# A change to a kernel

A Trainium2 kernel in raw Bass. Each change is traced through the code before it is run; then its result is given, and at the end why.

## The inputs

From the reference program:

~~~python
D_MODEL = 1024
BATCH = 1
SEQ = 256
DEPTH = 2
CHUNK = 64
N_META = 16
N_PAD = CHUNK - N_META
N_MIXERS = 2
RMS_EPS = 1e-6
L2_EPS = 1e-6
GDN_QK_HEADS = 8
GDN_V_HEADS = 16
GDN_HEAD_DIM = 128
GDN_CONV = 4
GDN_KEY_DIM = GDN_QK_HEADS * GDN_HEAD_DIM
GDN_VAL_DIM = GDN_V_HEADS * GDN_HEAD_DIM
GDN_QKV_DIM = 2 * GDN_KEY_DIM + GDN_VAL_DIM
GDN_IN = GDN_QKV_DIM + GDN_VAL_DIM + 2 * GDN_V_HEADS
ML_HEADS = 4
ML_QK_DIM = 128
ML_V_DIM = 256
ML_GATE_CAP = 15.0
ML_QK_TOT = ML_HEADS * ML_QK_DIM
ML_V_TOT = ML_HEADS * ML_V_DIM
ML_IN = 2 * ML_QK_TOT + 2 * ML_V_TOT + 2 * ML_HEADS
FFN_DIM = 2816
FFN_CONV = 3
N_GDN_LAYERS = (DEPTH + 1) // 2
N_ML_LAYERS = DEPTH // 2
CONV_WIDTH = 512
CONV_K = 3
SWA_HEADS = 8
SWA_KV_HEADS = 2
SWA_HEAD_DIM = 64
WINDOW = 128
SWA_BLOCK = 128
GLA_HEADS = 4
GLA_DK = 64
GLA_DV = 128
GLA_GATE_RANK = 16
GLA_GATE_TAU = 16.0
GLA_CHUNK = 64
MLA_HEADS = 4
MLA_Q_RANK = 256
MLA_KV_RANK = 128
MLA_NOPE = 64
MLA_ROPE = 32
MLA_V = 128
MLA_BLOCK = 128
def setup_inputs(seed=0):
    out = dict(first_inputs(seed))
    for name, value in second_inputs(seed + 1).items():
        if name != "x":
            out[name + "_2"] = value
    return out
def setup_inputs(seed=0):
    import zlib
    import numpy as np
    out = dict(_drawn_inputs(seed))
    spreads = {}
    factors = {'ev_sinks_2': 8.0,
     'od_gla_w_gate_2': 3.784,
     'od_gla_b_gate_2': 8.0,
     'od_gla_norm_g_2': 8.0,
     'od_mla_q_norm_g_2': 8.0,
     'od_mla_kv_norm_g_2': 8.0}
    for name, (base, spread) in spreads.items():
        noise = np.random.default_rng([zlib.crc32(name.encode()), seed]).standard_normal(out[name].shape)
        drawn = base * np.exp(spread * noise) if base else spread * noise
        out[name] = __import__('jax').numpy.asarray(drawn.astype(out[name].dtype))
    for name, factor in factors.items():
        out[name] = (out[name] * factor).astype(out[name].dtype)
    return out
~~~

## The kernel

This version passes the check below. Parts that the changes do not touch are left out, as marked.

~~~python
from contextlib import ExitStack
import numpy as np
import concourse.bass as bass
from concourse import mybir
from concourse.alu_op_type import AluOpType as ALU
F32 = mybir.dt.float32
F32R = mybir.dt.float32r
ACT = mybir.ActivationFunctionType
AX = mybir.AxisListType.X
P = 128
D = 1024
KC = D // P
N_META, SEQ = 16, 256
T1 = N_META + SEQ
# ... lines 15 to 24 left out
MH, MV = 4, 256
# ... lines 26 to 36 left out
WORK = 6720
# ... lines 38 to 46 left out
    def mark(self, name):
        self.seen += 1
        base, turns = self.loop or (0, 1)
        self.table[name] = (base, self.seen, turns)
        return self.sem, 1
    def repeat(self, turns):
        return _Repeat(self, turns)
    def at(self, name, i=None):
        if not self.counted and name not in self.table:
            return self.sem, 1
        base, seen, turns = self.table[name]
        per_turn = self.table.get(("per turn", base), 0)
        if i is None:
            return self.sem, base + (turns - 1) * per_turn + seen
        return self.sem, i * per_turn + (base + seen)
# ... lines 62 to 221 left out
    last = np.concatenate([a["ln_ffn_g_2"][1], a["ln_ffn_b_2"][1]])[None]
# ... lines 223 to 227 left out
def build(nc, stream, params, consts, mla, last_in, hs_in, out, table):
    ctx = ExitStack()
    def sb(name, shape):
        return ctx.enter_context(nc.sbuf_tensor(name, shape, F32))
    def sem(name):
        return ctx.enter_context(nc.semaphore(name))
    def shared(name, shape, other, other_shape):
        with nc.sbuf_tensor(name, shape, F32) as first:
            pass
        return first, ctx.enter_context(nc.sbuf_tensor(other, other_shape, F32R))
# ... lines 238 to 245 left out
    sq, sqr = shared("sq", [P, KC, T1], "sqr", [P, KC, T1])
    rs, rsr = shared("rs", [P, 2, T1], "rsr", [P, 2, T1])
    egr = ctx.enter_context(nc.sbuf_tensor("egr", [P, T1], F32R))
    pickr = ctx.enter_context(nc.sbuf_tensor("pickr", [P, 16], F32R))
# ... lines 250 to 257 left out
    work = sb("work", [P, WORK])
# ... lines 259 to 262 left out
    def cn(name, rows=P, lo=0, cols=None):
        a, b = CAT[name]
        return con[0:rows, a + lo:a + lo + cols if cols else b]
    ones, ident = cn("ones"), cn("ident")
# ... lines 267 to 284 left out
    def S(phase, engine):
        key = f"{phase}_{engine}"
        if key not in steps:
            steps[key] = Steps(sem(key), table, key)
        return steps[key]
# ... lines 290 to 330 left out
    def split_lo(dve, n, i=0):
        s = n % SLOTS
        dve.wait_ge(hi_split, i * 8 + splits(n))
        nc.vector.tensor_tensor(wlo[:, s, :], raw[:, s, :], whi[:, s, :].bitcast(F32), ALU.subtract).then_inc(block_split, 1)
# ... lines 335 to 356 left out
    def pe_tiles(pe, phase, g0, name, count=None, meanwhile=lambda k: None, behind=None):
# ... lines 358 to 362 left out
        for k in range(KC + 1 if phase != "gdn_in" else 0):
            if k < KC:
                w = slice(k * P, (k + 1) * P)
                pe.wait_ge(*S("norm", "act").at(f"{name}_hi{k}"))
# ... lines 367 to 373 left out
            if k:
                meanwhile(k - 1)
                w = slice((k - 1) * P, k * P)
                pe.wait_ge(*S("norm", "dve").at(f"{name}_lo{k - 1}"))
# ... lines 378 to 408 left out
    FIRST_TOKEN = {"ml_out": N_META - CONV_HALO, "up1": N_META - CONV_HALO, "down1": N_META}
# ... lines 410 to 429 left out
        def rows(k, i=None, ms=range(8), done=True):
# ... lines 431 to 471 left out
    def first_pe(pe, name, g):
        own, w = head_v[:, 0:P], pv("gdn_gates", 0, KC * GROWS).rearrange("p (k n) -> p k n", k=KC)
        pe.wait_ge(*S("init", "pool").at("ones"))
# ... lines 475 to 489 left out
    def native_pe(pe, phase, g0, name):
# ... lines 491 to 497 left out
        pe.wait_ge(*S("norm", "dve").at(f"{name}_lo{KC - 1}"))
    def first_act(act, name, g):
        for m in range(KC):
            act.wait_ge(hs_loaded[2 * m // KC], 16)
            nc.scalar.activation(sq[:, m, :], hs[:, m, :], ACT.Square).then_inc(*S("norm", "act").mark(f"{name}_{m}"))
# ... lines 503 to 509 left out
    def first_dve(dve, name, row):
# ... lines 511 to 514 left out
        for m in range(UNSCALED_ACT, KC):
            nc.vector.tensor_scalar(mix[:, m, :], hs[:, m, :], pv("norm_w", row * KC + m), None, ALU.mult).then_inc(*S("norm", "dve").mark(f"{name}_p{m}"))
# ... lines 517 to 522 left out
        for m in range(KC):
            dve.wait_ge(*S("norm", "act").at(f"{name}_hi{m}"))
            nc.vector.tensor_tensor(xs[:, KC + m, :], y[:, m, :], xs[:, m, :].bitcast(F32), ALU.subtract
                                    ).then_inc(*S("norm", "dve").mark(f"{name}_lo{m}"))
# ... lines 527 to 533 left out
    def pre_act_hi(act, name):
        for m in range(KC):
            act.wait_ge(*S("norm", "dve").at(f"{name}_x{m}"))
            nc.scalar.activation(xs[:, m, :], y[:, m, :], ACT.Copy).then_inc(*S("norm", "act").mark(f"{name}_hi{m}"))
    def mix_act(act, name, src, n, ready):
        ready(act)
        for k in range(n):
            nc.scalar.activation(hf[:, k, 0:src(k).shape[1]], src(k), ACT.Copy).then_inc(*S("norm", "act").mark(f"{name}_hi{k}"))
    def mix_dve(dve, name, src, n, ready):
        ready(dve)
        for k in range(n):
            T = src(k).shape[1]
            dve.wait_ge(*S("norm", "act").at(f"{name}_hi{k}"))
            nc.vector.tensor_tensor(hf[:, n + k, 0:T], src(k), hf[:, k, 0:T].bitcast(F32), ALU.subtract
                                    ).then_inc(*S("norm", "dve").mark(f"{name}_lo{k}"))
# ... lines 549 to 571 left out
    def post_act(act, name, g, phase):
        lo = POST_FIRST[name]
        for m in range(KC):
            wide_done(act, phase, m)
            nc.scalar.activation(sq[:, m, lo:T1], bank[(g - 8 + m) % 8][:, lo:T1], ACT.Square).then_inc(*S("norm", "act").mark(f"{name}_{m}"))
# ... lines 577 to 581 left out
    def post_dve(dve, name, g, row, split):
        v, lo = S("norm", "dve"), POST_FIRST[name]
        def scaled(m):
            dve.wait_ge(*S("norm", "act").at(f"{name}_{m}"))
            nc.vector.tensor_scalar(y[:, m, lo:T1], bank[(g - 8 + m) % 8][:, lo:T1], pv("norm_w", row * KC + m), None, ALU.mult).then_inc(bank_free, 1)
        scaled(0)
        for m in range(1, FIRST_SUM):
# ... lines 589 to 591 left out
            nc.vector.tensor_tensor(sq[:, 0, lo:T1], sq[:, 0, lo:T1], sq[:, m, lo:T1], ALU.add).then_inc(*v.mark(f"{name}_sum{m}"))
# ... lines 593 to 597 left out
    def add_y(dve, name, m):
        v, t = S("norm", "dve"), slice(POST_FIRST[name], T1)
        g, row = banked[name]
# ... lines 601 to 608 left out
        nc.vector.tensor_tensor(hs[:, m, t], hs[:, m, t], y[:, m, t], ALU.add).then_inc(*v.mark(f"{name}_h{m}"))
    def pair_sum(dve, name, m, T, lo=0):
        v = S("norm", "dve")
        dve.wait_ge(*S("norm", "act").at(f"{name}_{m}"))
        nc.vector.tensor_tensor(sq[:, m, lo:T], sq[:, m - 1, lo:T], sq[:, m, lo:T], ALU.add).then_inc(*v.mark(f"{name}_pair{m}"))
    def four_sum(dve, name, m, T, lo=0):
        v = S("norm", "dve")
        if m % 4 == 3:
            dve.wait_ge(*v.at(f"{name}_pair{m}"))
            nc.vector.tensor_tensor(sq[:, m, lo:T], sq[:, m - 2, lo:T], sq[:, m, lo:T], ALU.add).then_inc(*v.mark(f"{name}_four{m}"))
    def eight_sum(dve, name, T, lo=0):
        v = S("norm", "dve")
        dve.wait_ge(*v.at(f"{name}_four{KC - 1}"))
        nc.vector.tensor_tensor(sq[:, KC - 1, lo:T], sq[:, 3, lo:T], sq[:, KC - 1, lo:T], ALU.add).then_inc(*v.mark(f"{name}_eight"))
# ... lines 623 to 634 left out
    def next_dve(dve, post, name, row, phase):
        t = slice(PRE_FIRST[name], T1)
        def lo(m):
            dve.wait_ge(*S("norm", "act").at(f"{name}_hi{m}"))
            nc.vector.scalar_tensor_tensor(xs[:, KC + m, t], hs[:, m, t], pv("norm_w", row * KC + m), xs[:, m, t].bitcast(F32),
                                           ALU.mult, ALU.subtract).then_inc(*S("norm", "dve").mark(f"{name}_lo{m}"))
# ... lines 641 to 653 left out
    def next_act(act, post, name, row, g, phase):
        t = slice(PRE_FIRST[name], T1)
        split_hi(act, fourth(phase))
        for m in range(KC):
            act.wait_ge(*S("norm", "dve").at(f"{post}_h{m}"))
            nc.scalar.activation(xs[:, m, t], hs[:, m, t], ACT.Copy, scale=pv("norm_w", row * KC + m)).then_inc(*S("norm", "act").mark(f"{name}_hi{m}"))
            nc.scalar.activation(sq[:, m, t], hs[:, m, t], ACT.Square).then_inc(*S("norm", "act").mark(f"{name}_{m}"))
# ... lines 661 to 664 left out
    def last_dve(dve, post, name):
        def lo(m):
            dve.wait_ge(*S("norm", "act").at(f"{name}_hi{m}"))
            nc.vector.tensor_tensor(xs[:, KC + m, 0:T2], X(m), xs[:, m, 0:T2].bitcast(F32), ALU.subtract
                                    ).then_inc(*S("norm", "dve").mark(f"{name}_lo{m}"))
# ... lines 670 to 675 left out
    def last_act(act, post, name):
        for m in range(KC):
            act.wait_ge(*S("norm", "dve").at(f"{post}_h{m}"))
            nc.scalar.activation(xs[:, m, 0:T2], X(m), ACT.Copy).then_inc(*S("norm", "act").mark(f"{name}_hi{m}"))
# ... lines 680 to 783 left out
    def ffn_dve(dve, f, g0):
        st, a_, b0 = S("ffn", "dve"), S("ffn", "act"), FIRST_BLOCK[f"up{f}"]
        T = T1 if f < 2 else T2
        dve.wait_ge(*S("norm", "act").at(f"pre{2 * f + 1}_scale" if f < 2 else f"ln{2 * f - 4}v_scale"))
        def pair(j, i, base):
# ... lines 789 to 809 left out
            else:
# ... lines 811 to 818 left out
                nc.vector.scalar_tensor_tensor(cv[:, t % 8 + 1, 0:T2], tiles[1][0][:, 0:T2], w_bias[:, 2 * j + 1:2 * j + 2], cv[:, t % 8, 0:T2],
                                               ALU.add, ALU.mult).then_inc(bank_free, 2)
# ... lines 821 to 825 left out
    def ffn_pool(pool, f, g0):
        st, t = S("ffn", "pool"), slice(FFN_OUT[f], T1 if f < 2 else T2)
        def pair(j, i, base):
# ... lines 829 to 842 left out
            nc.gpsimd.tensor_tensor(lo, h, hi.bitcast(F32), ALU.subtract).then_inc(conv_taken, 2)
# ... lines 844 to 859 left out
    at = lambda ap, c: ap[:, CHUNKS[c][0]:CHUNKS[c][0] + CHUNKS[c][1]]
# ... lines 861 to 900 left out
    g_row, rk_r = rsr[0:GROWS, 0, :], rsr[0:GROWS, 1, :]
# ... lines 902 to 905 left out
    pick = lambda t: pickr[:, t:t + 1].to_broadcast([P, P])
    g_all, rk_all = rsr[:, 0, :], rsr[:, 1, :]
    ssq_all = work[:, 6400:6400 + T1]
# ... lines 909 to 915 left out
    def gdn_gates_act(act):
        g, a_ = G["gdn_g"], S("gdn", "act")
        A = nc.scalar.activation
        rows = lambda name: pv(name, rows=GROWS)
# ... lines 920 to 928 left out
        A(identr[:, :], ident, ACT.Copy).then_inc(*a_.mark("identr"))
        A(negr[:, :], cn("neg_chunk"), ACT.Copy).then_inc(*a_.mark("negr"))
        A(pickr[:, :], cn("pick"), ACT.Copy).then_inc(*a_.mark("pickr"))
        A(stripr[:, :], cn("strip"), ACT.Copy).then_inc(*a_.mark("stripr"))
    def gdn_gates_dve(dve):
        v, a_ = S("gdn", "dve"), S("gdn", "act")
        dve.wait_ge(*a_.at("softplus"))
        nc.vector.scalar_tensor_tensor(row_t, row_x, 0.0, row_t, ALU.max, ALU.add).then_inc(*v.mark("sp"))
        dve.wait_ge(*v.at("sp"))
        nc.vector.tensor_scalar(row_t, row_t, pv("gdn_a_log", rows=GROWS), -1.0, ALU.mult, ALU.mult).then_inc(*v.mark("rows"))
    def gdn_squares_pool(pool):
        pl, c0 = S("gdn", "pool"), CONV0["gdn_in"]
        pool.wait_ge(*S("gin", "dve").at(f"u{NATIVE - 1}"))
        nc.gpsimd.memset(rsr[:, :, :].bitcast(F32), 0.0).then_inc(*pl.mark("clear_rows"))
        nc.gpsimd.memset(egr[:, :].bitcast(F32), 0.0).then_inc(*pl.mark("clear_eg"))
        nc.gpsimd.memset(tabs[:, 0:GROWS], 0.0).then_inc(*pl.mark("clear_tok"))
        nc.gpsimd.memset(ssq_all, 0.0).then_inc(*pl.mark("clear_ssq"))
        for t in range(2 * GK):
            pool.wait_ge(conv_taken, 8 + c0 + t + 1)
            dst = (mix, sq)[t // GK][:, t % GK, :]
            nc.gpsimd.tensor_tensor(dst, big[:, t, :], big[:, t, :], ALU.mult).then_inc(*pl.mark(f"sq{t}"))
            pool.wait_ge(*pl.at(f"sq{t}"))
            nc.gpsimd.tensor_copy(sq_hi(t), dst).then_inc(*pl.mark(f"sq_hi{t}"))
            pool.wait_ge(*pl.at(f"sq_hi{t}"))
            nc.gpsimd.tensor_tensor(sq_lo(t), dst, sq_hi(t).bitcast(F32), ALU.subtract).then_inc(*pl.mark(f"sq_lo{t}"))
# ... lines 954 to 1004 left out
    def gdn_pe(pe):
        m, v, a_, pl = S("gdn", "pe"), S("gdn", "dve"), S("gdn", "act"), S("gdn", "pool")
# ... lines 1007 to 1010 left out
        for c in range(NCH):
            last = tr(bank[6][:, c * GROWS:(c + 1) * GROWS], row_t[:, first(c)], ident[0:GROWS, 0:GROWS])
# ... lines 1013 to 1024 left out
        for c, (lo, n) in enumerate(CHUNKS):
            mm(bank[1][0:GROWS, lo:lo + n], tok[:, c, :], upto[:, 0:n], start=True, stop=True)
            mm(bank[6][:, 144 + c * GV:160 + c * GV], upto, tok[:, c, 0:GV], start=True, stop=True)
            last = mm(bank[6][:, 192 + c * GV:208 + c * GV], ones, tok[:, c, 0:GV], start=True, stop=True)
# ... lines 1029 to 1048 left out
        def transposed0(l):
            pe.wait_ge(*(v.at(f"U0_{l - 1}") if l else pl.at("cU")))
            for g in range(2):
                last = tr(bank[2][:, 256 + g * P:384 + g * P], U0[:, g * P:(g + 1) * P], ident)
# ... lines 1053 to 1063 left out
        def v_tokens(g):
# ... lines 1065 to 1069 left out
            for a in range(2):
                for c in (1, 2):
                    last = tr(bank[KB[g % 2]][:, a * 256 + (c - 1) * P:a * 256 + c * P], at(big[:, 16 + 2 * g + a, :], c), ident)
            last.then_inc(*m.mark(f"vt{g}"))
        for k in range(GK):
# ... lines 1075 to 1096 left out
            tr(bank[5][:, 0:P], at(kn, 1), ident).then_inc(*m.mark(f"kt{k}"))
# ... lines 1098 to 1114 left out
            if k == 4:
                z_pe(pe, 1)
                pe.wait_ge(*a_.at("cD"))
                tr(bank[2][:, 256:384], kn0, ident).then_inc(*m.mark("ckst"))
            if k == 5:
                pe.wait_ge(*a_.at("kst"))
                pe.wait_ge(*pl.at("v0"))
                for g in range(2):
                    last = tr(bank[2][:, 256 + g * P:384 + g * P], v0[:, g * P:(g + 1) * P], ident)
# ... lines 1124 to 1222 left out
        def prior(n):
# ... lines 1224 to 1232 left out
            if c == 1:
# ... lines 1234 to 1237 left out
                for a in range(2):
                    last = mm(bank[7][:, 256 * a:256 * a + 256], pick(2 * k + a), egr[:, FULL], start=True, stop=True)
# ... lines 1240 to 1277 left out
        def squares(g, heads):
            for h in heads:
                pe.wait_ge(*a_.at(f"sq{h}"))
                last = mm(bank[7][0:GROWS, 0:T1], strip(h), o_sq[h % 7], start=False, stop=(h % 8 == 7))
                last.then_inc(*m.mark(f"ss{h}"))
# ... lines 1283 to 1288 left out
        row = lambda h: gdn_row_pe(pe, h)
        for n in range(NSTEP + 2):
            if n < NSTEP:
                prior(n)
            for h in ROWS_FIRST.get(n, ()):
                row(h)
# ... lines 1295 to 1305 left out
            for h in ROWS_LAST.get(n, ()):
                row(h)
# ... lines 1308 to 1313 left out
        v, a_ = S("gdn", "dve"), S("gdn", "act")
        pe.wait_ge(*v.at(f"ro{h // 8}"))
        read = {0: v.at("S11"), 5: v.at("d14"), 6: v.at("d15"), 8: a_.at("ln1")}
# ... lines 1317 to 1323 left out
        v, a_ = S("gdn", "dve"), S("gdn", "act")
        pe.wait_ge(*{2: a_.at("v14"), 3: a_.at("v15"), 4: v.at("o14"), 5: v.at("o15"), 6: v.at("f7"), 7: v.at("f14"),
                     0: v.at("f15"), 1: v.at("f13")}[b])
    def gdn_act(act):
        m, v, a_, pl = S("gdn", "pe"), S("gdn", "dve"), S("gdn", "act"), S("gdn", "pool")
# ... lines 1329 to 1348 left out
        A(egr[0:GROWS, :], eg_row, ACT.Copy).then_inc(*a_.mark("eg_hi"))
# ... lines 1350 to 1450 left out
        def row_scale(g):
            ro = (g_row, rk_r)[g]
            act.wait_ge(*m.at(f"ss{8 * g + 7}"))
# ... lines 1454 to 1460 left out
        def square(h):
            if h > 6:
                act.wait_ge(*m.at(f"ss{h - 7}"))
            A(o_sq[h % 7], big[:, 16 + h, :], ACT.Square).then_inc(*a_.mark(f"sq{h}"))
# ... lines 1465 to 1500 left out
    def gdn_dve(dve):
        m, v, a_, pl = S("gdn", "pe"), S("gdn", "dve"), S("gdn", "act"), S("gdn", "pool")
        tt, ts, stt = nc.vector.tensor_tensor, nc.vector.tensor_scalar, nc.vector.scalar_tensor_tensor
        dve.wait_ge(*a_.at("rk_hi"))
        tt(rk_r[32:48], rk_row[32:48], rk_r[32:48].bitcast(F32), ALU.subtract).then_inc(*v.mark("rk"))
# ... lines 1506 to 1511 left out
        tt(g_row[32:48], bank[1][32:48, 0:T1], g_row[32:48].bitcast(F32), ALU.subtract).then_inc(*v.mark("g_row"))
# ... lines 1513 to 1516 left out
        tt(by_c(bias), tok[:, :, GV:2 * GV], by_c(G_tok), ALU.subtract).then_inc(*v.mark("bias"))
        dve.wait_ge(*v.at("bias"))
        tt(el, bank[6][:, 192:240], bias, ALU.add).then_inc(*v.mark("ela"))
        tt(c_tmp.rearrange("p (t k g) -> p t k g", t=2, g=2), bank[6][:, 240:272].rearrange("p (t k g) -> p t k g", t=2, g=2),
           cn("khead").unsqueeze(1).unsqueeze(3).to_broadcast([P, 2, GK, 2]), ALU.mult).then_inc(*v.mark("c_tmp"))
# ... lines 1522 to 1526 left out
        tt(egr[32:48, :], eg_row[32:48], egr[32:48, :].bitcast(F32), ALU.subtract).then_inc(*v.mark("eg"))
# ... lines 1528 to 1532 left out
        def above0(l):
            dve.wait_ge(*m.at(f"cY{l}"))
            tt(U0, U0, bank[2][:, CB], ALU.subtract).then_inc(*v.mark(f"U0_{l}"))
# ... lines 1536 to 1551 left out
        for i in range(31, 0, -1):
# ... lines 1553 to 1558 left out
            tt(u_lane[:, 0:i, i:32], u_lane[:, 0:i, i:32], t, ALU.subtract).then_inc(*v.mark(f"u{i}"))
# ... lines 1560 to 1597 left out
        for n in range(NSTEP + 3):
            if n < NSTEP:
# ... lines 1600 to 1603 left out
                for a in range(2):
                    h = 2 * k + a
                    stt(d_buf[n % 3][:, a * P:(a + 1) * P], bank[n % 2][:, a * P:(a + 1) * P], col(eG, c, h), at(big[:, 16 + h, :], c),
                        ALU.mult, ALU.add).then_inc(*v.mark(f"d{n}" if a else f"d{n}a"))
# ... lines 1608 to 1621 left out
            if 2 <= n < NSTEP + 2:
# ... lines 1623 to 1626 left out
                if c == 1:
                    dve.wait_ge(*m.at(f"s{n - 2}"))
                    for a in range(2):
                        h = 2 * k + a
                        stt(state[:, h, :], state[:, h, :], col(gt, 1, h), bank[6][:, a * P:(a + 1) * P],
                            ALU.mult, ALU.add).then_inc(*v.mark(f"S{n - 2}" if a else f"S{n - 2}a"))
            if n in (5, 7, 9):
                split_lo(dve, FIRST_BLOCK["gdn_out"] + n // 2 - 2)
            if n == 13:
                dve.wait_ge(*a_.at("ro0"))
                tt(g_row[32:48], o_row[32:48], g_row[32:48].bitcast(F32), ALU.subtract).then_inc(*v.mark("ro0"))
# ... lines 1638 to 1642 left out
        tt(rk_r[32:48], o_row[32:48], rk_r[32:48].bitcast(F32), ALU.subtract).then_inc(*v.mark("ro1"))
# ... lines 1644 to 1650 left out
    def gdn_lo(dve, k):
        dve.wait_ge(*S("norm", "act").at(f"gdn_hi{k}"))
        nc.vector.tensor_tensor(hf[:, 16 + k, :], big[:, 32 + k, :], hf[:, k, :].bitcast(F32), ALU.subtract).then_inc(*S("norm", "dve").mark(f"gdn_lo{k}"))
# ... lines 1654 to 1658 left out
    def gdn_pool(pool):
        m, v, a_, pl = S("gdn", "pe"), S("gdn", "dve"), S("gdn", "act"), S("gdn", "pool")
        tt = nc.gpsimd.tensor_tensor
# ... lines 1662 to 1672 left out
        for g in range(2):
            tt(later_g[:, g * P:(g + 1) * P], cn("later"), st[:, g:g + 1].to_broadcast([P, P]), ALU.mult).then_inc(*pl.mark(f"later{g}"))
        for k in range(GK):
# ... lines 1676 to 1682 left out
            if k == 4:
# ... lines 1684 to 1692 left out
                tt(pairs_of(U0, P), over(ident, 2), pairs_of(U0, P), ALU.subtract).then_inc(*pl.mark("cU"))
# ... lines 1694 to 1701 left out
                    pool.wait_ge(*a_.at("o0"))
                    pool.wait_ge(*v.at(f"o{n}"))
                    tt(big[:, 32 + h, :], big[:, 32 + h, :], big[:, 16 + h, :], ALU.mult).then_inc(*pl.mark(f"x{h}"))
    JB = ((0, 128), (128, 128), (256, 16))
    Q0 = FIRST_TOKEN["ml_out"]
    QLO = tuple(max(lo, Q0) for lo, _ in JB)
    OFF = (0, T1 - Q0, T1 - Q0 + 144)
    LAST, WIDE = OFF[2], OFF[2] + 16
# ... lines 1710 to 1715 stand in the diff
    rden = work[:, 3360 + Q0:3632]
    vt = work[:, 3640:4408].rearrange("p (b d) -> p b d", b=3)
    n_sq = [work[:, 5176 + s * T1 + Q0:5176 + (s + 1) * T1] for s in range(2)]
    d_sq = work[:, 6424 + Q0:6424 + T1]
    ML_FIRST = 13
    _b = lambda n: bank[(G["ml_in"] + n) % 8]
    ML_A, ML_B, ML_C, ML_D, ML_E, ML_F = (_b(n) for n in (5, 6, 7, 10, 11, 12))
    ml_bank = lambda t: _b(t) if t < ML_FIRST else _b(8 + (t - ML_FIRST) % 2)
    VB = [(ML_D, ML_E)] + [(ML_A, ML_B)] * (MH - 1)
    def ml_gates_act(act, split):
        g, s, v = G["ml_in"], S("ml", "act"), S("ml", "dve")
# ... lines 1727 to 1729 left out
        A(i_row, bank[g % 8][0:MH, 0:T1], ACT.Copy).then_inc(*s.mark("row_i"))
        A(f_row, bank[g % 8][32:32 + MH, 0:T1], ACT.Copy).then_inc(bank_free, 1)
        act.wait_ge(*v.at("row_f"))
        A(f_row, f_row, ACT.Identity, bias=pv("ml_fb", rows=MH)).then_inc(*s.mark("fb"))
        A(i_row, i_row, ACT.Identity, bias=pv("ml_ib", rows=MH)).then_inc(*s.mark("ib"))
# ... lines 1735 to 1746 left out
    def ml_product(dve, t):
        s = S("ml", "dve")
# ... lines 1749 to 1755 left out
    def ml_gates_dve(dve):
        s, a_ = S("ml", "dve"), S("ml", "act")
        ts, stt, tt = nc.vector.tensor_scalar, nc.vector.scalar_tensor_tensor, nc.vector.tensor_tensor
        dve.wait_ge(*S("norm", "act").at("pre2_scale"))
        dve.wait_ge(*S("ml", "pool").at("clear"))
        dve.wait_ge(bank_free, 8 + G["ml_in"] + 1)
        tt(i_row, i_row, rs[0:MH, 0, :], ALU.mult).then_inc(*s.mark("row_i"))
        tt(f_row, f_row, rs[0:MH, 0, :], ALU.mult).then_inc(*s.mark("row_f"))
# ... lines 1764 to 1769 left out
        tt(f_row, f_row, s_row, ALU.subtract).then_inc(*s.mark("logf"))
        ml_tile_dve(dve, 4)
        dve.wait_ge(*s.at("logf"))
        nc.vector.tensor_tensor_scan(bsum_row, f_row, f_row, 0.0, ALU.add, ALU.min).then_inc(*s.mark("bsum"))
        dve.wait_ge(*a_.at("i"))
        dve.wait_ge(*s.at("bsum"))
        stt(c_row, i_row, GATE_CAP, bsum_row, ALU.mult, ALU.subtract).then_inc(*s.mark("c"))
        ml_tile_dve(dve, 5)
        dve.wait_ge(*s.at("c"))
        nc.vector.tensor_tensor_scan(cmax_row, c_row, c_row, NEG, ALU.max, ALU.max).then_inc(*s.mark("cmax"))
        ml_tile_dve(dve, 6)
        dve.wait_ge(*s.at("cmax"))
# ... lines 1782 to 1787 stand in the diff
        o = big[:, ML_TILES[t - 1], asked(t)]
        nc.scalar.activation(o, o, ACT.Sigmoid).then_inc(*a_.mark(f"og{t}"))
    def ml_in_act(act):
        b0 = FIRST_BLOCK["ml_in"]
        ml_gates_act(act, lambda t: split_hi(act, b0 + t + TAIL))
        for t in range(4, 6):
            split_hi(act, b0 + t + TAIL)
        nc.scalar.preload_act_table_set(SIGMOID)
        for t in range(1, 5):
            ml_sigmoid(act, t)
# ... lines 1798 to 1803 stand in the diff
        if t < ML_FIRST + 2:
            pe.wait_ge(bank_free, 8 + G["ml_in"] + t - ML_FIRST + 9)
        else:
            pe.wait_ge(*S("ml", "dve").at(f"tile{t - 2}"))
        for k in range(KC):
            last = three(ml_bank(t)[:, asked(t)], n % SLOTS, k, xs[:, k, asked(t)], xs[:, KC + k, asked(t)], k == 0, k == KC - 1)
        last.then_inc(block_used, 1)
    def ml_tokens_pe(pe):
        m, v = S("ml", "pe"), S("ml", "dve")
        pe.wait_ge(*v.at("m"))
        pe.wait_ge(bank_free, 8 + G["ml_in"] + 8)
        for b, (lo, n) in enumerate(JB):
            last = nc.tensor.transpose(ML_C[0:n, 4 * b:4 * b + 4], c_row[:, lo:lo + n], ident[0:MH, 0:MH])
        last.then_inc(*m.mark("ctok"))
    def ml_weights_pe(pe, h):
# ... lines 1819 to 1827 stand in the diff
        last.then_inc(*m.mark(f"S{h}"))
    def ml_values_pe(pe, h):
        m, v, a_ = S("ml", "pe"), S("ml", "dve"), S("ml", "act")
        if h:
            pe.wait_ge(*v.at(f"Z{h - 1}"))
            pe.wait_ge(*a_.at(f"em{h - 1}"))
        if h == 0:
            pe.wait_ge(bank_free, 8 + G["ml_in"] + 12)
# ... lines 1836 to 1838 left out
        for d in range(2):
            for b, (lo, n) in enumerate(JB):
                last = nc.tensor.transpose(VB[h][d][0:n, b * P:(b + 1) * P], big[:, 8 + 2 * h + d, lo:lo + n], ident)
            last.then_inc(*m.mark(f"vt{h}{d}"))
    def ml_outputs_pe(pe, h):
        m, v, a_, pl = S("ml", "pe"), S("ml", "dve"), S("ml", "act"), S("ml", "pool")
# ... lines 1845 to 1847 left out
        if h:
            pe.wait_ge(*v.at(f"w{h - 1}1"))
        pe.wait_ge(*pl.at(f"P{h}"))
        for d in range(3):
            for b, lo in enumerate(QLO):
                w = ones if d == 2 else vt[:, b, d * P:(d + 1) * P]
                last = nc.tensor.matmul((ML_D, ML_E, ML_F)[d][:, lo:T1], w, pbuf[h % 2][:, OFF[b]:OFF[b] + T1 - lo], start=(b == 0), stop=(b == 2))
            last.then_inc(*m.mark(f"n{h}{d}"))
# ... lines 1856 to 1864 stand in the diff
        ml_tile_pe(pe, 13)
        ml_values_pe(pe, 0)
        ml_tile_pe(pe, 14)
        for h in range(MH):
            ml_outputs_pe(pe, h)
            if h + 1 < MH:
                ml_values_pe(pe, h + 1)
            ml_tile_pe(pe, 15 + 3 * h)
            if h + 1 < MH:
                ml_weights_pe(pe, h + 1)
            ml_norm_pe(pe, h)
            if h + 1 < MH:
                ml_tile_pe(pe, 16 + 3 * h)
                ml_tile_pe(pe, 17 + 3 * h)
    def ml_banks_read(pe, b):
        v = S("ml", "dve")
# ... lines 1881 to 1887 left out
    def ml_act(act):
        m, v, a_ = S("ml", "pe"), S("ml", "dve"), S("ml", "act")
        A = nc.scalar.activation
        step = lambda t: split_hi(act, FIRST_BLOCK["ml_in"] + t + TAIL)
        def weights(h):
# ... lines 1893 to 1895 left out
            A(em[h % 2], ML_B[:, Q0:T1], ACT.Exp, scale=-2.0).then_inc(*a_.mark(f"em{h}"))
# ... lines 1897 to 1905 left out
        def squares(h):
            for d in range(2):
                act.wait_ge(*m.at(f"n{h}{d}"))
                if h:
                    act.wait_ge(*m.at(f"ss{h - 1}"))
                A(n_sq[d], (ML_D, ML_E)[d][:, Q0:T1], ACT.Square).then_inc(*a_.mark(f"sq{h}{d}"))
# ... lines 1912 to 1914 left out
            A(d_sq, ML_F[:, Q0:T1], ACT.Square).then_inc(*a_.mark(f"ds{h}"))
# ... lines 1916 to 1920 left out
        def high(h):
            for k in (2 * h, 2 * h + 1):
                act.wait_ge(*v.at(f"o{k // 2}{k % 2}"))
                A(hf[:, ML_HALF + k, Q0:T1], mix[:, k, Q0:T1], ACT.Copy).then_inc(*S("norm", "act").mark(f"ml_hi{k}"))
# ... lines 1925 to 1928 left out
        for h in range(MH):
            squares(h)
            if h + 1 < MH:
# ... lines 1932 to 1934 left out
            if h + 1 < MH:
                weights(h + 1)
            scale(h)
            if h + 1 < MH:
# ... lines 1939 to 1947 left out
    def ml_dve(dve):
        m, v, a_ = S("ml", "pe"), S("ml", "dve"), S("ml", "act")
        ts, stt, tt = nc.vector.tensor_scalar, nc.vector.scalar_tensor_tensor, nc.vector.tensor_tensor
        def weights(h):
            dve.wait_ge(*m.at(f"rows{h}"))
            if h:
                dve.wait_ge(*v.at(f"P{h - 1}"))
            for b, (lo, n) in enumerate(JB):
                ts(zbuf[0:n, OFF[b]:OFF[b] + T1 - QLO[b]], ML_A[0:n, QLO[b]:T1], work[0:n, 2180 + 4 * b + h:2181 + 4 * b + h], 0.0,
                   ALU.subtract, ALU.max).then_inc(*v.mark(f"Z{h}" if b == 2 else f"Z{h}{b}"))
        def masked(h):
            dve.wait_ge(*m.at(f"S{h}"))
            dve.wait_ge(*a_.at(f"E{h}"))
            if h > 1:
# ... lines 1962 to 1967 stand in the diff
            tt(d_sq, d_sq, em[h % 2], ALU.max).then_inc(*v.mark(f"max{h}"))
        def total(h):
            dve.wait_ge(*m.at(f"ss{h}"))
            dve.wait_ge(*v.at(f"max{h}"))
            if h:
                dve.wait_ge(*v.at(f"w{h - 1}1"))
            stt(rden, d_sq, RMS_EPS * MV, ML_F[:, Q0:T1], ALU.mult, ALU.add).then_inc(*v.mark(f"t{h}"))
        def scaled(h):
            dve.wait_ge(*a_.at(f"rs{h}"))
            for d in range(2):
                stt(mix[:, 2 * h + d, Q0:T1], (ML_D, ML_E)[d][:, Q0:T1], pv("ml_norm", 2 * h + d), rden, ALU.mult, ALU.mult).then_inc(*v.mark(f"w{h}{d}"))
        def gated(h):
            for d in range(2):
# ... lines 1981 to 1984 left out
                tt(mix[:, k, Q0:T1], mix[:, k, Q0:T1], big[:, 16 + k, Q0:T1], ALU.mult).then_inc(*v.mark(f"o{h}{d}"))
        def low(h):
            for k in (2 * h, 2 * h + 1):
                dve.wait_ge(*S("norm", "act").at(f"ml_hi{k}"))
                tt(hf[:, ML_HALF + 8 + k, Q0:T1], mix[:, k, Q0:T1], hf[:, ML_HALF + k, Q0:T1].bitcast(F32), ALU.subtract
                   ).then_inc(*S("norm", "dve").mark(f"ml_lo{k}"))
        dve.wait_ge(*m.at("ctok"))
        nc.vector.tensor_copy(c_tok[:, 0:8], ML_C[:, 0:8]).then_inc(*v.mark("ctoka"))
        nc.vector.tensor_copy(c_tok[0:16, 8:12], ML_C[0:16, 8:12]).then_inc(*v.mark("ctok"))
        dve.wait_ge(*v.at("ctok"))
        weights(0)
        ml_tile_dve(dve, 12)
        masked(0)
# ... lines 1998 to 2003 stand in the diff
                weights(h + 1)
            total(h)
            if h + 1 < MH:
                masked(h + 1)
            scaled(h)
            if h + 1 < MH:
                ml_tile_dve(dve, 16 + 3 * h)
                if h < 2:
                    gated(h)
                else:
                    low(h - 1)
                if h == 1:
                    low(0)
                ml_tile_dve(dve, 17 + 3 * h)
        for h in (2, 3):
            gated(h)
# ... lines 2020 to 2026 stand in the diff
        for h in range(MH):
            pool.wait_ge(*v.at(f"P{h}"))
            for b, (lo, n) in enumerate(JB):
                d = QLO[b] - lo
                o = pbuf[h % 2][0:n, OFF[b]:OFF[b] + n - d]
                nc.gpsimd.tensor_tensor(o, o, cn("upto")[0:n, d:n], ALU.mult).then_inc(*pl.mark(f"P{h}" if b == 2 else f"P{h}{b}"))
    X = lambda k: hs[:, k, N_META:T1]
    yt, sqt = (lambda m: y[:, m, 0:T2]), (lambda m: sq[:, m, 0:T2])
    YSUM = 3
    def ln_src(name):
# ... lines 2037 to 2044 left out
    def ln_act(act, n, which, layer, phase):
        name, g, a_ = f"ln{n}", G[f"lm{n}"], S("norm", "act")
# ... lines 2047 to 2050 left out
        for m in range(KC):
            act.wait_ge(*S("norm", "dve").at(f"{name}_c{m}"))
            if phase:
                nc.scalar.activation(xs[:, m, 0:T2], yt(m), ACT.Copy, scale=gain[:, m:m + 1]).then_inc(*a_.mark(f"{name}_hi{m}"))
# ... lines 2055 to 2063 left out
    def ln_dve(dve, n, which, layer, phase, wide, split):
        name, g = f"ln{n}", G[f"lm{n}"]
        st, a_ = S("norm", "dve"), S("norm", "act")
# ... lines 2067 to 2069 left out
        for m in range(KC):
            wide_done(dve, wide, m)
            stt(yt(m), X(m), ALPHA, bank[(g - 8 + m) % 8][:, 0:T2], ALU.mult, ALU.add).then_inc(*st.mark(f"{name}_y{m}"))
            if 1 <= m < YSUM:
# ... lines 2074 to 2076 left out
                nc.vector.tensor_tensor(total, yt(0) if m == 1 else total, yt(m), ALU.add).then_inc(*st.mark(f"{name}_ysum{m}"))
# ... lines 2078 to 2081 left out
        if phase:
            dve.wait_ge(*a_.at(f"{name}_bhi"))
            nc.vector.tensor_tensor(xs[:, KC:2 * KC, T2:TB], alone(beta, 2), xs[:, 0:KC, T2:TB].bitcast(F32), ALU.subtract
                                    ).then_inc(*st.mark(f"{name}_blo"))
            split()
        def lo(m):
            dve.wait_ge(*a_.at(f"{name}_hi{m}"))
            stt(xs[:, KC + m, 0:T2], yt(m), gain[:, m:m + 1], xs[:, m, 0:T2].bitcast(F32), ALU.mult, ALU.subtract
                ).then_inc(*st.mark(f"{name}_lo{m}"))
        dve.wait_ge(*S("norm", "pe").at(name + "m"))
        for m in range(KC):
            stt(yt(m), bank[g % 8][:, 0:T2], -1.0 / D, yt(m), ALU.mult, ALU.add).then_inc(*st.mark(f"{name}_c{m}"))
# ... lines 2094 to 2153 left out
        bk, wb, a_ = od_bank(t), w_bias[:, t % 8:t % 8 + 1], S("od", "act")
# ... lines 2155 to 2176 left out
    qrot = [work[0:96, 4160 + h * T2:4160 + (h + 1) * T2] for h in range(4)]
    krot = [work[0:96, 5184 + h * T2:5184 + (h + 1) * T2] for h in range(4)]
# ... lines 2179 to 2181 left out
    krr, tmp96 = work[0:96, 6208:6464], work[0:96, 6464:6720]
# ... lines 2183 to 2201 left out
    def swa_transposes(pe, j):
        n, us = JOBS[j]
        W, U = 128 * (n + 1), len(us)
        for t in range(8):
# ... lines 2206 to 2210 left out
            last = nc.tensor.transpose(bank[SCORE_BANKS[j][t // 4]][:, t % 4 * 128:t % 4 * 128 + 128],
                                       swa_p[j][:, i * W + kb * 128:i * W + kb * 128 + 128], ident)
# ... lines 2213 to 2239 left out
    def even_pe(pe):
        ev_tile_pe(pe, 6)
        pe.wait_ge(bank_free, 8 + G["ev_out"])
        for b in range(2):
            last = nc.tensor.transpose(bank[6][:, b * 128:(b + 1) * 128], big[:, 17, b * 128:(b + 1) * 128], ident)
# ... lines 2245 to 2264 left out
        v, m, a_ = S("swa", "dve"), S("swa", "pe"), S("swa", "act")
# ... lines 2266 to 2317 left out
    def even_dve(dve):
        v, m, a_, e = S("swa", "dve"), S("swa", "pe"), S("swa", "act"), S("ev", "dve")
        ts, stt, tt = nc.vector.tensor_scalar, nc.vector.scalar_tensor_tensor, nc.vector.tensor_tensor
# ... lines 2321 to 2337 left out
        def taps(t):
# ... lines 2339 to 2342 left out
            for tap in (1, 2):
                dve.wait_ge(*v.at(f"z{t}_{tap - 1}"))
                stt(o[:, tap:], z[:, 0:T2 - tap], w[tap], o[:, tap:], ALU.mult, ALU.add).then_inc(*v.mark(f"z{t}_{tap}"))
        def masked(j):
# ... lines 2347 to 2350 left out
            mk = (mask if n else mask[:, 128:256]).unsqueeze(1).to_broadcast([P, per, W])
# ... lines 2352 to 2354 left out
            for b in range(2):
                stt(pr[:, b * per:(b + 1) * per, :], bank[SCORE_BANKS[j][b]][:, :].rearrange("p (u w) -> p u w", u=per), 64 ** -0.5, mk,
                    ALU.mult, ALU.add).then_inc(*v.mark(f"s{j}_{b}"))
# ... lines 2358 to 2362 left out
            tt(es, sk, mx, ALU.subtract).then_inc(*v.mark(f"es{j}"))
            ts(ng, mx, -1.0, None, ALU.mult).then_inc(*v.mark(f"e{j}"))
        def weights(j):
# ... lines 2366 to 2370 left out
            tt(sm, sm, es, ALU.add).then_inc(*v.mark(f"sd{j}"))
# ... lines 2372 to 2380 left out
        def low(k):
            dve.wait_ge(*S("norm", "act").at(f"ev_hi{k}"))
            tt(hf[:, 8 + k, 0:T2], mix[:, k, 0:T2], hf[:, k, 0:T2].bitcast(F32), ALU.subtract).then_inc(*S("norm", "dve").mark(f"ev_lo{k}"))
# ... lines 2384 to 2412 left out
    LA, LB = (work[:, 256 + 512 * s:768 + 512 * s].rearrange("p (b c) -> p b c", b=2) for s in range(2))
# ... lines 2414 to 2422 left out
    go = [sq[:, h, 0:T2] for h in range(4)]
    gs = [sq[:, 4 + h, 0:T2] for h in range(4)]
# ... lines 2425 to 2452 left out
        A, v, a_ = nc.scalar.activation, S("gla", "dve"), S("gla", "act")
# ... lines 2454 to 2463 left out
    def gla_keys_dve(dve, parts):
        v, tt = S("gla", "dve"), nc.vector.tensor_tensor
        b = decay_sum
        for part in parts:
            if part < PH:
                K4 = KG[part].rearrange("p t (n k) -> p t n k", k=64)
                r = RR[:, :, 0:NG].rearrange("p t (n g) -> p t n g", g=PH)[:, :, :, part]
                tt(K4, b.rearrange("p t (n k) -> p t n k", k=64), r.unsqueeze(3).to_broadcast([P, 2, NG // PH, 64]), ALU.subtract
# ... lines 2472 to 2474 left out
            else:
                n = part - PH
                size = 64 << n
                for t in range(2):
                    halves = b[:, t, :].rearrange("p (n two k) -> p n two k", two=2, k=size)
                    r = halves[:, :, 0, size - 1].unsqueeze(2).to_broadcast([P, T2 // (2 * size), size])
                    for dst, half in ((KP[n], 0), (QP[n], 1)):
                        tt(dst[:, t, :].rearrange("p (n k) -> p n k", k=size), halves[:, :, half, :], r, ALU.subtract
                           ).then_inc(*v.mark(f"k{part}" if t and half else f"k{part}{t}{half}"))
    def gla_gate_pe(pe):
# ... lines 2485 to 2488 left out
        for j in range(2):
            o = OD_C[0][:, j * 256:(j + 1) * 256]
            mm(o, ones[0:1, :], MLAW[0:1, 1792:2048], start=True, stop=False)
            last = mm(o, glow[:, j * 128:(j + 1) * 128], pv("gla_w", 0, 256, 16), start=False, stop=True)
        last.then_inc(*S("gla", "pe").mark("gate"))
    def gla_cumulate_pe(pe):
        mm, upto = nc.tensor.matmul, cn("upto")
        pe.wait_ge(*S("gla", "dve").at("la"))
        for t in range(2):
            o, w = OD_C[0][:, t * 256:(t + 1) * 256], slice(t * 128, (t + 1) * 128)
            mm(o[:, 0:128], LA[:, 0, w], upto, start=True, stop=True)
            mm(o[:, 128:256], LA[:, 0, w], ones, start=True, stop=False)
            last = mm(o[:, 128:256], LA[:, 1, w], upto, start=False, stop=True)
        last.then_inc(*S("gla", "pe").mark("b"))
    def gla_values_pe(pe):
# ... lines 2504 to 2506 left out
        for h in range(4):
            for j in range(2):
                last = nc.tensor.transpose(OD_C[2 + j][:, h * 128:(h + 1) * 128], big[:, 4 + h, j * 128:(j + 1) * 128], ident)
        last.then_inc(*m.mark("vt"))
    def gla_outputs_pe(pe):
        mm, m, v, a_ = nc.tensor.matmul, S("gla", "pe"), S("gla", "dve"), S("gla", "act")
# ... lines 2513 to 2518 left out
        for h in range(4):
            pe.wait_ge(*a_.at(f"sq{h}"))
            mm(GB[h][:, 0:T2], ones, gs[h], start=True, stop=True).then_inc(*m.mark(f"ss{h}"))
# ... lines 2522 to 2556 left out
    def odd_act(act):
        m, a_, d, dp = S("gla", "pe"), S("gla", "act"), S("mla", "act"), S("mla", "pe")
        A = nc.scalar.activation
        tile = lambda t: od_tile_act(act, t)
        def squared(t):
            od_copied(act, t)
            A(csq[t], big[:, 12 + t, 0:T2], ACT.Square).then_inc(*d.mark(f"sq{t}"))
# ... lines 2564 to 2638 left out
        for h in range(4):
            act.wait_ge(*m.at(f"o{h | 1}"))
            A(gs[h], GO[h], ACT.Square).then_inc(*a_.mark(f"sq{h}"))
        nc.scalar.preload_act_table_set(LN_EXP)
        for h in range(4):
            act.wait_ge(*m.at(f"ss{h}"))
# ... lines 2645 to 2651 left out
    def odd_dve(dve):
        m, v, a_, pl = S("gla", "pe"), S("gla", "dve"), S("gla", "act"), S("gla", "pool")
        ts, stt, tt = nc.vector.tensor_scalar, nc.vector.scalar_tensor_tensor, nc.vector.tensor_tensor
        tile = lambda t: od_tile_dve(dve, t)
        keys = lambda *parts: gla_keys_dve(dve, parts)
        def masks():
            dve.wait_ge(*m.at(f"s{PARTS[-1]}"))
            dve.wait_ge(*pl.at("gp"))
            for h in range(4):
                for lo in (0, 64):
                    both = lambda ap: ap[lo:lo + 64].rearrange("p (b q) -> p b q", q=256)[:, :, lo:128]
                    mask = cn("upto")[lo:lo + 64, lo:128].unsqueeze(1).to_broadcast([64, 2, 128 - lo])
                    tt(both(gp[h]), both(GB[h][:, :]), mask, ALU.mult).then_inc(*v.mark(f"p{lo}{h}"))
                nc.vector.tensor_copy(gp[h][:, 128:256], GB[h][:, 128:256]).then_inc(*v.mark(f"p{h}"))
        def low(k):
            dve.wait_ge(*S("norm", "act").at(f"od_hi{k}"))
            tt(hf[:, OD_HALF[8 + k], 0:T2], mix[:, k, 0:T2], hf[:, OD_HALF[k], 0:T2].bitcast(F32), ALU.subtract
# ... lines 2669 to 2678 left out
        stt(LA, LB, -1.0 / 16, LA, ALU.mult, ALU.add).then_inc(*v.mark("la"))
# ... lines 2680 to 2688 left out
        tt(groups(QG), groups(decay_sum), RR.unsqueeze(3).to_broadcast([P, 2, NG, GR]), ALU.subtract).then_inc(*v.mark("dq"))
# ... lines 2690 to 2724 left out
        a_, pl = S("gla", "act"), S("gla", "pool")
# ... lines 2726 to 2752 left out
    mla_p = [work[:, 0:512], work[:, 512:1536]]
    mla_t = [work[:, 2048:2560], work[:, 2560:3584]]
    mla_s = lambda n, k: work[:, 4096 + 8 * k + 4 * n:4100 + 8 * k + 4 * n]
    MK = [OD_C[1 - h // 2][0:64, (h % 2) * T2:(h % 2 + 1) * T2] for h in range(4)]
    def mla_norm_pe(pe):
        mm, a_ = nc.tensor.matmul, S("mla", "act")
        pe.wait_ge(*a_.at("sq2"))
        for t in range(2):
            mm(OD_C[1][:, 0:T2], ones, csq[t], start=(t == 0), stop=(t == 1))
        mm(OD_C[1][:, T2:2 * T2], ones, csq[2], start=True, stop=True).then_inc(*S("mla", "pe").mark("ss"))
    def mla_heads_pe(pe):
        m, v, a_, mm = S("mla", "pe"), S("mla", "dve"), S("mla", "act"), nc.tensor.matmul
# ... lines 2765 to 2793 left out
    def mla_transposes_pe(pe, n):
        W = 128 * (n + 1)
        pe.wait_ge(*S("mla", "dve").at(f"p{n}"))
        for j in range(n + 1):
            for u in range(4):
                last = nc.tensor.transpose(MS[n][j][:, u * 128:(u + 1) * 128], mla_p[n][:, u * W + j * 128:u * W + (j + 1) * 128], ident)
# ... lines 2800 to 2808 left out
    def mla_norm_act(act):
        m, a_ = S("mla", "pe"), S("mla", "act")
        A = nc.scalar.activation
        act.wait_ge(*m.at("ss"))
# ... lines 2813 to 2818 left out
        v, a_ = S("mla", "dve"), S("mla", "act")
        stt, tt = nc.vector.scalar_tensor_tensor, nc.vector.tensor_tensor
# ... lines 2821 to 2824 left out
    def mla_rope_key(dve):
        v, tt = S("mla", "dve"), nc.vector.tensor_tensor
# ... lines 2827 to 2831 left out
        for h in range(4):
            tt(krot[h][64:96], krr[64:96], tmp96[64:96], ALU.add).then_inc(*v.mark(f"kr{h + 2}"))
    def mla_rope_queries(dve):
        m, v = S("mla", "pe"), S("mla", "dve")
        tt = nc.vector.tensor_tensor
        cos = cn("cos", 96)
        for n, h in enumerate(HEADS):
# ... lines 2839 to 2844 left out
            tt(qrot[h][64:96], qrot[h][64:96], tmp96[64:96], ALU.add).then_inc(*v.mark(f"q{h}"))
    def mla_masked(dve, n):
# ... lines 2847 to 2853 left out
        for b in range(n + 1):
            nc.vector.scalar_tensor_tensor(pr[:, b * per:(b + 1) * per, :], MS[n][b][:, :].rearrange("p (u w) -> p u w", u=per), 96 ** -0.5, mk,
                                           ALU.mult, ALU.add).then_inc(*v.mark(f"s{n}_{b}"))
# ... lines 2857 to 2876 left out
    def last_pe(pe, ready):
# ... lines 2878 to 2893 left out
        def row(k):
# ... lines 2895 to 2918 left out
    def last_norm_dve(dve):
        v, m, a_, g0 = S("last", "dve"), S("last", "pe"), S("last", "act"), G["down3"]
# ... lines 2921 to 2923 left out
        for c in range(2):
            for d in range(2):
                dve.wait_ge(*m.at(f"y{c}{d}"))
                dve.wait_ge(*a_.at(f"x{c}{d}"))
                nc.vector.tensor_tensor(last_out[c][d], acc(c, d), last_out[c][d], ALU.add).then_inc(*v.mark(f"y{c}{d}"))
# ... lines 2929 to 2933 left out
            for d in range(2):
                stt(last_out[c][d], last_out[c][d], last_mean[c][:, 0:1], last_gain[d], ALU.subtract, ALU.mult).then_inc(*v.mark(f"c{c}{d}"))
            dve.wait_ge(*a_.at(f"rs{c}"))
            for d in range(2):
                dve.wait_ge(*v.at(f"c{c}{d}"))
                stt(last_out[c][d], last_out[c][d], last_scale[c], last_beta[d], ALU.mult, ALU.add).then_inc(*v.mark(f"o{c}{d}"))
# ... lines 2940 to 2944 left out
        v, a_ = S("last", "dve"), S("last", "act")
# ... lines 2946 to 2959 left out
    def mix_ready(name):
        return lambda pe, k, i: pe.wait_ge(*S("norm", "dve").at(f"{name}_lo{k}"))
# ... lines 2962 to 2968 left out
    def _(pool):
        nc.gpsimd.memset(head_v[:, :], 1.0).then_inc(*S("init", "pool").mark("ones"))
# ... lines 2971 to 3126 left out
~~~

## The check

Each version is built for the chip and then run in the instruction-level simulator with its race detector on. The run must end, and the outputs must be finite and agree with the reference within bounds. A version can fail by a data race, a semaphore race, a deadlock, NaN or inf, wrong values, a read of memory that it has not written, or a refusal by the build. The simulator fills memory that was never written with NaN and refuses most reads of bytes that still belong to an earlier tile.

## Change 1, to the kernel above

~~~diff
--- before.py
+++ after.py
@@ -1710,6 +1710,8 @@
     asked = lambda t: slice(Q0 if ML_TILES[t - 1] < 4 or ML_TILES[t - 1] >= 16 else 0, T1)
     r4 = lambda n: work[0:MH, n * T1:(n + 1) * T1]
     f_row, i_row, s_row, t4_row, bsum_row, cmax_row, m_row, c_row = (r4(n) for n in range(8))
+    HL = 32 + MH
+    cmax_r, m_r = rsr[0:HL, 1, :], egr[0:HL, :]
     c_tok = work[:, 2180:2192]
     zbuf, pbuf = work[:, 2200:2632], [work[:, 2640:3072], work[:, 5992:6424]]
     em = [work[:, 3080 + Q0:3352], work[:, 5720 + Q0:5992]]
@@ -1782,6 +1784,10 @@
         tt(m_row, cmax_row, bsum_row, ALU.add).then_inc(*s.mark("m"))
         for t in range(7, 12):
             ml_tile_dve(dve, t)
+            if t in (9, 10):
+                name, row, rounded = (("cmax", cmax_row, cmax_r), ("m", m_row, m_r))[t - 9]
+                dve.wait_ge(*a_.at(f"{name}_hi"))
+                tt(rounded[32:HL], row, rounded[0:MH].bitcast(F32), ALU.subtract).then_inc(*s.mark(f"{name}_lo"))
     def ml_sigmoid(act, t):
         a_ = S("ml", "act")
         act.wait_ge(*((bank_free, 8 + G["ml_in"] + t + 1) if t < ML_FIRST else S("ml", "dve").at(f"tile{t}")))
@@ -1798,6 +1804,10 @@
         nc.scalar.preload_act_table_set(LN_EXP)
         for t in range(6, 13):
             split_hi(act, b0 + t + TAIL)
+            if t in (8, 9):
+                name, row, rounded = (("cmax", cmax_row, cmax_r), ("m", m_row, m_r))[t - 8]
+                act.wait_ge(*S("ml", "dve").at(name))
+                nc.scalar.activation(rounded[0:MH], row, ACT.Copy).then_inc(*S("ml", "act").mark(f"{name}_hi"))
     def ml_tile_pe(pe, t):
         n = FIRST_BLOCK["ml_in"] + t
         pe.wait_ge(block_split, splits(n))
@@ -1819,9 +1829,10 @@
         m, v, a_ = S("ml", "pe"), S("ml", "dve"), S("ml", "act")
         if h:
             pe.wait_ge(*a_.at(f"vt{h}1"))
-        sel = ident[:, h:h + 1].to_broadcast([P, P])
-        nc.tensor.matmul(ML_A[:, Q0:T1], sel, work[:, 5 * T1 + Q0:6 * T1], start=True, stop=True)
-        nc.tensor.matmul(ML_B[:, Q0:T1], sel, work[:, 6 * T1 + Q0:7 * T1], start=True, stop=True).then_inc(*m.mark(f"rows{h}"))
+        pe.wait_ge(*v.at("m_lo"))
+        sel = pickr[0:HL, h:h + 1].to_broadcast([HL, P])
+        nc.tensor.matmul(ML_A[:, Q0:T1], sel, cmax_r[:, Q0:T1], start=True, stop=True)
+        nc.tensor.matmul(ML_B[:, Q0:T1], sel, m_r[:, Q0:T1], start=True, stop=True).then_inc(*m.mark(f"rows{h}"))
         pe.wait_ge(*v.at(f"P{h - 1}" if h else "ctok"))
         for b, (lo, n) in enumerate(JB):
             last = nc.tensor.matmul(ML_C[0:n, OFF[b]:OFF[b] + T1 - QLO[b]], big[:, 4 + h, lo:lo + n], big[:, h, QLO[b]:T1], start=True, stop=True)
@@ -1856,9 +1867,8 @@
     def ml_norm_pe(pe, h):
         m, a_ = S("ml", "pe"), S("ml", "act")
         pe.wait_ge(*a_.at(f"ds{h}"))
-        for d in range(2):
-            last = nc.tensor.matmul(ML_F[:, Q0:T1], ones, n_sq[d], start=(d == 0), stop=(d == 1))
-        last.then_inc(*m.mark(f"ss{h}"))
+        pe.wait_ge(*S("ml", "dve").at(f"nn{h}"))
+        nc.tensor.matmul(ML_F[:, Q0:T1], ones, n_sq[0], start=True, stop=True).then_inc(*m.mark(f"ss{h}"))
     def ml_pe(pe):
         ml_tokens_pe(pe)
         ml_weights_pe(pe, 0)
@@ -1962,6 +1972,9 @@
                 dve.wait_ge(*m.at(f"n{h - 2}2"))
             tt(pbuf[h % 2][:, 0:LAST], zbuf[:, 0:LAST], ML_C[:, 0:LAST], ALU.mult).then_inc(*v.mark(f"Pa{h}"))
             tt(pbuf[h % 2][0:16, LAST:WIDE], zbuf[0:16, LAST:WIDE], ML_C[0:16, LAST:WIDE], ALU.mult).then_inc(*v.mark(f"P{h}"))
+        def both_squares(h):
+            dve.wait_ge(*a_.at(f"sq{h}1"))
+            tt(n_sq[0], n_sq[0], n_sq[1], ALU.add).then_inc(*v.mark(f"nn{h}"))
         def larger(h):
             dve.wait_ge(*a_.at(f"ds{h}"))
             dve.wait_ge(*a_.at(f"em{h}"))
@@ -1998,6 +2011,7 @@
         ml_tile_dve(dve, 13)
         ml_tile_dve(dve, 14)
         for h in range(MH):
+            both_squares(h)
             larger(h)
             ml_tile_dve(dve, 15 + 3 * h)
             if h + 1 < MH:
@@ -2020,7 +2034,6 @@
             low(h)
     def ml_pool(pool):
         v, pl = S("ml", "dve"), S("ml", "pool")
-        nc.gpsimd.memset(work[:, 5 * T1:7 * T1], 0.0).then_inc(*pl.mark("clear_rows"))
         nc.gpsimd.memset(vt[:, 2, :], 0.0).then_inc(*pl.mark("clear_vt"))
         for q in pbuf:
             nc.gpsimd.memset(q[:, LAST:WIDE], 0.0).then_inc(*pl.mark("clear"))
~~~

### Trace

1. The diff, hunk by hunk.
 - Names: `HL = 36`; `cmax_r = rsr[0:36, 1, :]`, `m_r = egr[0:36, :]`, both F32R.
 - `ml_gates_dve`: after tiles 9 and 10, a subtract into rows 32:36, marks `cmax_lo` and `m_lo`.
 - `ml_in_act`: after splits 8 and 9, a Copy into rows 0:4, marks `cmax_hi` and `m_hi`.
 - `ml_weights_pe`: waits `m_lo`; row matmuls into ML_A and ML_B use `pickr` over 36 rows instead of `ident` over 128.
 - `ml_norm_pe`: one matmul of `n_sq[0]`, with a wait on `nn{h}`.
 - `ml_dve`: new `both_squares(h)`, called before `larger(h)`.
 - `ml_pool`: memset of `work[:, 5*T1:7*T1]` and mark `clear_rows` removed.

2. Who writes the 36 rows the PE reads? Rows 0:4 come from ACT (`rounded[0:MH]`), rows 32:36 from DVE (`rounded[32:HL]`). Rows 4:32 have no new writer. For `egr`, the GDN phase did `memset(egr[:, :].bitcast(F32), 0.0)` and later `A(egr[0:GROWS, :], eg_row, ACT.Copy)`. Its printed matmul `pick(2 * k + a), egr[:, FULL]` read all 128 partitions, so those rows are written and had to be finite for zero selectors to work. For `rsr`, `shared` closes `rs` before opening `rsr` with the same shape, so the two overlay. Rows 4:32 of half 1 hold either GDN leftovers after the full memset of `rsr`, or norm values written through `rs`. Either is written memory, and both are values that the passing program consumed. NaN times zero does not appear from the printed writers.

3. Does the selector pick rows h and 32+h? The constant `pick` itself is not printed. In GDN, `egr[0:48]` is the rounded row, then rows 32:48 are replaced by the remainder: `tt(egr[32:48, :], eg_row[32:48], egr[32:48, :]...)`. The sum wanted for head t is therefore row t plus row 32+t, and `pick(t)` is column t of `pickr`. Rows 16:32 hold another quantity and must have zero weight. Columns h = 0..3 fit the new layout, with all rows 4..31 excluded. `pickr` has its own allocation and its only printed writer is the GDN Copy, so it survives to this phase.

4. Precision. hi is the rounded row and lo is the rounded remainder, the pattern GDN uses for its gate rows. The sum recovers the row closely. Selector entries of 0 and 1 are exact. The formerly fp32 `ident` product becomes a two-part one with no dropped cross term that matters, since the selector has no low part. This closes in favour of the values.

5. Hi and lo ordering. ACT at t=8 waits `S("ml","dve").at("cmax")`, then writes and marks `cmax_hi`. DVE at t=9 takes index 0, waits `cmax_hi`, subtracts, marks `cmax_lo`. At t=9 ACT takes index 1 and waits `m`; DVE at t=10 waits `m_hi` and marks `m_lo`. Index arithmetic agrees on both sides. DVE reading `cmax_row` after its own scan might be a same-engine hazard, but `cmax_hi` arrives only after ACT saw the completed `cmax`. The same holds for `m`. PE waits `m_lo`, later on the same DVE semaphore than `cmax_lo`; DVE is a strict FIFO by the Trainium skill's PSUM page, and ACT's writes are covered through DVE's waits.

6. Can the new waits close a cycle? ACT has issued the hi splits up to `b0 + 8 + TAIL` before waiting `cmax`. DVE needs tiles 4 and 5 before `cmax` and tile 6 before `m`; their hi splits lie at or below 6+TAIL. PE tiles up to 6 wait for none of the new marks, and the printed `ml_tile_pe` has no wait on `m_lo`. DVE then runs tiles 7 and 8, and tile 9 needs at most split 9+TAIL, which ACT issues directly after `cmax_hi`. Tile 10 needs 10+TAIL, issued after `m_hi`, which waits only for `m`, already made before tile 7. ACT's slot reuse for these splits depends on PE tiles that come before `ml_weights_pe`, which are not held by these marks. The body of `ml_tile_dve` is left out; under this pairing no cycle forms.

7. Does anyone still use `rsr` half 1 or `egr` when ACT writes? The gates read `rs[0:MH, 0, :]`, half 0. GDN and earlier norms precede `cmax` through the wait on `pre2_scale` and data dependencies. `ml_product` is partly left out, so its half of `rs` cannot be read off; the printed gate lines show the layer's scale in half 0. A later norm may overwrite half 1 only after the `ml_out` banks, behind all four row matmuls on PE. `egr` has no printed later use.

8. Operand rules. Both inputs of the subtract start at partition 0; only the output starts at 32. The Trainium skill's hang condition concerns two SBUF inputs in different quadrants, so it is not met; an output in another quadrant merely makes an instruction held. PE reads stationary [36, 128] and moving [36, T1−Q0], both F32R, both from partition 0, within one bank. The broadcast selector has GDN's form. Copy is in every activation table set, so the preload of LN_EXP stays valid.

9. Squares, h=0. ACT writes `n_sq[0]` and `n_sq[1]`, marking `sq00` and `sq01`. DVE waits `sq01`; ACT's FIFO covers `sq00`. It adds in place and marks `nn0`. PE waits `ds0` and `nn0`, then issues `ss0`. For h=1, ACT waits `ss0` before either overwrite; `ss0` follows PE's read of `n_sq[0]` and, through `nn0`, DVE's read of `n_sq[1]`. h=3 repeats this with `ss2`. The sum over both halves is unchanged mathematically, with one fp32 add moved ahead.

10. Could `nn` deadlock? DVE formerly waited `ds{h}` at this place, which ACT issues after `sq{h}1`. The new wait is weaker and earlier. PE reaches norm after tile 15+3h and weights(h+1), whose `P{h}` predates this loop trip; `Z{h+1}` does not depend on norm(h). `total(h)` waits `ss{h}` after `nn{h}` in DVE order. No cycle.

11. The removed memset. Its purpose was the 128-row read of work rows 5 and 6, now gone. Rows 0:4 are written by the scan and the add before use. The printed gate wait is `S("ml", "pool").at("clear")`, a mark that remains, and its count is rebuilt by the table. The printed `clear_rows` mark in GDN belongs to another semaphore. No printed ML line waits on the removed name.

12. Weighing. No printed line leads to a fault. The riskiest new access is PE's read of `cmax_r` in memory overlaid with `rs`: its order is closed by `pe.wait_ge(*v.at("m_lo"))`, and its idle rows by the earlier full memset and finite norm writes. Remaining doubt lies in the unprinted users of `rs` half 1 and the unprinted `pick`. The forecast is a pass.

Verdict before the run: it passes the check (chance of passing: 80 in 100).

### Result

The version read memory that it had not written, or went out of bounds.

~~~text
RuntimeError: Attempt to read data for sbuf tensor rsr (id: 20) accessed memory that's potentially conflicting with
  - rs (line 235, 
~~~

## Trying a fix

The message refuses a read of `rsr` on bytes that belong to `rs`, id 20 being the read tensor; line 235 is the `with nc.sbuf_tensor` in `shared`, and the text is cut after it. The change's only new read of `rsr` by PE is `cmax_r[:, Q0:T1]`, 36 rows of half 1. ACT writes rows 0:4 and DVE rows 32:36. Rows 4:32 were last written through `rsr` in GDN; likely a left-out norm then wrote half 1 through `rs`. Step 2 accepts such bytes as finite, but they belong to the other tensor. A repair must write the idle rows through `rsr`, after that norm and before `cmax_hi`. Pool, where the change removed the old clear, can do it before its `clear` marks. `egr` has no overlay.

~~~diff
--- before.py
+++ after.py
@@ -2035,4 +2035,6 @@
     def ml_pool(pool):
         v, pl = S("ml", "dve"), S("ml", "pool")
+        pool.wait_ge(*S("norm", "act").at("pre2_scale"))
+        nc.gpsimd.memset(cmax_r.bitcast(F32), 0.0).then_inc(*pl.mark("clear_rows"))
         nc.gpsimd.memset(vt[:, 2, :], 0.0).then_inc(*pl.mark("clear_vt"))
         for q in pbuf:
~~~

The memset gives all 36 rows to `rsr`. DVE waits for the last `clear`, whose count includes the new mark, before it makes `cmax`; ACT waits for `cmax`, so both row writes follow the memset, and PE follows through `m_lo`. Pool's wait on `pre2_scale` matches DVE's own and should close no cycle. The remaining risk is a left-out use of `rs` half 1 after `pre2_scale`, or the unprinted `pick`; a pass is likelier. Chance of passing: 77 in 100.

The patched version passed the check.

The run confirms that clearing the 36 rows through `rsr` ends the refusal; the patched version was not run on a chip. The patch cures the fault. That `pre2_scale` follows the last write of `rs` half 1 before these reads is a guess at left-out lines, tested only by this run. "A repair must write the idle rows through `rsr`" is too strict: an operand in memory that shares no bytes with `rs`, with its idle rows cleared, would also avoid this refusal. "before `cmax_hi`" holds for this clear, which covers rows 0:4. Pool's `vt` and `pbuf` clears now wait for `pre2_scale` too.

## Why change 1 failed

The rule comes from the check's description: most reads are refused while their bytes belong to an earlier tile, and here a zero weight did not exempt a row. Before the change the row matmuls read `work`, whose rows Pool cleared, so they did not touch the overlay. On a chip rows 4:32 would hold leftover values multiplied by zero weights if `pick` is as assumed; finite leftovers would do no harm, but their values are not printed.

The trace in hindsight. Step 2 went wrong. It saw the overlay ("the two overlay") and that rows 4:32 had no new writer, then closed with "Either is written memory, and both are values that the passing program consumed". The question was which name wrote them last. The printed code gave a warning: `shared` returns two tensors over one place, and `ml_gates_dve` reads `rs[0:MH, 0, :]` after `pre2_scale`, so `rs` is in use between GDN's `rsr` clear and this read. That line shows half 0; the `rs` write to half 1 is not printed and follows from the message. GDN's `memset(rsr[:, :, :].bitcast(F32), 0.0)` covered GDN's own 128-row views, `g_all` and `rk_all`, but not a read after `rs` had been written again.

Step 12 repeated the fault with "finite norm writes" as the closing line. Step 7 asked only about the ordering of users of half 1, not the ownership of its rows. Step 11 rightly found the removed memset's old read gone, yet did not ask what plays its part for the new operand. In the patched version a clear through `rsr` plays that part.

To carry over. When a change moves an operand onto a buffer that shares its bytes with another name, list the last writer, by name, of all the bytes read, those of zero-weighted rows too: most reads are refused unless each was written through the name that is read, after the last write through the other.
